# A change to a kernel

A Trainium2 kernel in Tile. Each change is traced through the code before it is run; then its result is given, and at the end why.

## The inputs

From the reference program:

~~~python
D_MODEL = 2048
BATCH = 1
SEQ = 256
DEPTH = 1
N_MEM = 256
BRANCH_W = 1024
N_BRANCH = 3
CHUNK = 128
SG_GROUPS = 8
SG_GROUP_W = BRANCH_W // SG_GROUPS
SSM_GROUP_W = 16
SSM_GROUPS = BRANCH_W // SSM_GROUP_W
SSM_STATE = 64
XA_HEADS = 4
XA_HEAD_DIM = BRANCH_W // XA_HEADS
N_IN = 7 * BRANCH_W + N_BRANCH * D_MODEL
EPS = 1e-6
DT_MIN = 1e-3
DT_MAX = 1e-1
EIG_CLIP = 1e-4
kernel_name = 'hybrid_sg_s5_memxattn_trunk'
_drawn_inputs = setup_inputs
def setup_inputs(seed: int = 0) -> dict:
    key = jax.random.key(seed)
    ks = jax.random.split(key, 26)
    f32 = jnp.float32
    def nrm(k, shape, scale):
        return jax.random.normal(k, shape, f32) * scale
    L, D, W = DEPTH, D_MODEL, BRANCH_W
    G, H, P = SSM_GROUPS, SSM_GROUP_W, SSM_STATE
    x = nrm(ks[0], (BATCH, SEQ, D), 1.0)
    mem = nrm(ks[1], (BATCH, N_MEM, D), 1.0)
    pre_norm_g = 1.0 + nrm(ks[2], (L, D), 0.05)
    post_norm_g = 1.0 + nrm(ks[3], (L, D), 0.05)
    mem_norm_g = 1.0 + nrm(ks[4], (L, D), 0.05)
    w_in = nrm(ks[5], (L, D, N_IN), D ** -0.5)
    sg_ln_g = 1.0 + nrm(ks[6], (L, W), 0.05)
    sg_ln_b = nrm(ks[7], (L, W), 0.01)
    sg_w = nrm(ks[8], (L, SG_GROUPS, CHUNK, CHUNK), 0.5 * CHUNK ** -0.5)
    sg_b = 1.0 + nrm(ks[9], (L, SG_GROUPS, CHUNK), 0.1)
    ssm_a_re = -0.5 + nrm(ks[10], (L, G, P), 0.01)
    ssm_a_im = jnp.broadcast_to(math.pi * jnp.arange(P, dtype=f32), (L, G, P))
    ssm_log_dt = jax.random.uniform(ks[11], (L, G), f32, math.log(DT_MIN), math.log(DT_MAX))
    ssm_b_re = nrm(ks[12], (L, G, P, H), (2 * H) ** -0.5)
    ssm_b_im = nrm(ks[13], (L, G, P, H), (2 * H) ** -0.5)
    ssm_c_re = nrm(ks[14], (L, G, H, P), P ** -0.5)
    ssm_c_im = nrm(ks[15], (L, G, H, P), P ** -0.5)
    ssm_d = nrm(ks[16], (L, G, H), 0.5)
    glu_w = nrm(ks[17], (L, W, W), W ** -0.5)
    glu_b = nrm(ks[18], (L, W), 0.01)
    xa_wk = nrm(ks[19], (L, D, W), D ** -0.5)
    xa_wv = nrm(ks[20], (L, D, W), D ** -0.5)
    w_branch = nrm(ks[21], (L, N_BRANCH, W, D), W ** -0.5)
    w_out = nrm(ks[22], (L, D, D), D ** -0.5)
    return {'x': x, 'mem': mem, 'pre_norm_g': pre_norm_g, 'post_norm_g': post_norm_g,
            'mem_norm_g': mem_norm_g, 'w_in': w_in, 'sg_ln_g': sg_ln_g, 'sg_ln_b': sg_ln_b,
            'sg_w': sg_w, 'sg_b': sg_b, 'ssm_a_re': ssm_a_re, 'ssm_a_im': ssm_a_im,
            'ssm_log_dt': ssm_log_dt, 'ssm_b_re': ssm_b_re, 'ssm_b_im': ssm_b_im,
            'ssm_c_re': ssm_c_re, 'ssm_c_im': ssm_c_im, 'ssm_d': ssm_d, 'glu_w': glu_w,
            'glu_b': glu_b, 'xa_wk': xa_wk, 'xa_wv': xa_wv, 'w_branch': w_branch, 'w_out': w_out}
def setup_inputs(seed=0):
    import zlib
    import numpy as np
    out = dict(_drawn_inputs(seed))
    spreads = {}
    factors = {'mem_norm_g': 8.0,
     'sg_ln_g': 29.974,
     'sg_ln_b': 200.0,
     'ssm_a_re': 64.0,
     'ssm_a_im': 30.184,
     'ssm_log_dt': 30.504,
     'ssm_b_re': 41.464,
     'ssm_b_im': 41.36,
     'ssm_c_re': 41.208,
     'ssm_c_im': 41.704,
     'glu_w': 26.779,
     'glu_b': 200.0,
     'sg_b': 5.263,
     'ssm_d': 3.41}
    for name, (base, spread) in spreads.items():
        noise = np.random.default_rng([zlib.crc32(name.encode()), seed]).standard_normal(out[name].shape)
        drawn = base * np.exp(spread * noise) if base else spread * noise
        out[name] = __import__('jax').numpy.asarray(drawn.astype(out[name].dtype))
    for name, factor in factors.items():
        out[name] = (out[name] * factor).astype(out[name].dtype)
    return out
~~~

## The kernel

This version passes the check below.

~~~python
import math
from contextlib import ExitStack
import concourse.bass as bass
import concourse.tile as tile
from concourse import mybir
from concourse.masks import make_identity
from concourse._compat import with_exitstack
F32 = mybir.dt.float32
F32R = mybir.dt.float32r
I32 = mybir.dt.int32
BF16 = mybir.dt.bfloat16
AF = mybir.ActivationFunctionType
ALU = mybir.AluOpType
AX = mybir.AxisListType
PSUM = bass.MemoryType.PSUM
P = 128
D = 2048
T = 256
W = 1024
NQ = 32
EPS = 1e-6
EIG_CLIP = 1e-4
LOG2E = 1.4426950408889634
LN2_HI = 0.693359375
LN2_LO = -2.12194440054690583e-4
INV2PI = 1.0 / (2.0 * math.pi)
PI2_1 = 6.28125
PI2_2 = 0.0019340515136718750
PI2_3 = 2.0 * math.pi - PI2_1 - PI2_2
RND = 12582912.0
AHEAD = 250
BEHIND = 0
NWARM = 8
VPAD = 112
CM_OFF = 352 // 4
RT = (0.7, 1.0, 0.5, 0.8, 0.4, 0.9, 1.45)
GELU_S = 2.0 * math.sqrt(2.0 / math.pi)
GELU_C = 0.044715
@with_exitstack
def trunk(ctx: ExitStack, tc: tile.TileContext, I, out):
    nc = tc.nc
    v, a, g, pe = nc.vector, nc.scalar, nc.gpsimd, nc.tensor
    xp = ctx.enter_context(tc.tile_pool(name="xp", bufs=1))
    xp.tile([P, 96], F32, name="xpad")
    const = ctx.enter_context(tc.tile_pool(name="const", bufs=1))
    big = ctx.enter_context(tc.tile_pool(name="big", bufs=1))
    rawp = ctx.enter_context(tc.tile_pool(name="rawp", bufs=3))
    hip = ctx.enter_context(tc.tile_pool(name="hip", bufs=3))
    wk = ctx.enter_context(tc.tile_pool(name="wk", bufs=2))
    s5p = ctx.enter_context(tc.tile_pool(name="s5p", bufs=2))
    s5c = ctx.enter_context(tc.tile_pool(name="s5c", bufs=1))
    accp = ctx.enter_context(tc.tile_pool(name="accp", bufs=2, space=PSUM))
    bup = ctx.enter_context(tc.tile_pool(name="bup", bufs=2, space=PSUM))
    yp = ctx.enter_context(tc.tile_pool(name="yp", bufs=1, space=PSUM))
    miscp = ctx.enter_context(tc.tile_pool(name="miscp", bufs=1, space=PSUM))
    ctx.enter_context(tc.manual_schedule(engines={mybir.EngineType.PE}))
    n_ = [0]
    def nm(s):
        n_[0] += 1
        return f"{s}_{n_[0]}"
    def slot(tag, shape, dt=F32):
        return big.tile(shape, dt, tag=tag, name=nm(tag))
    def small(shape, dt=F32):
        s = nm("sm")
        return const.tile(shape, dt, tag=s, name=s)
    def load(src):
        t = rawp.tile([P, 2048], F32, tag="raw", name=nm("raw"))
        nc.sync.dma_start(out=t, in_=src)
        return t
    def halves(off):
        t = hip.tile([P, 2 * 1024 + 128], F32R, tag="hl", name=nm("hl"))
        return t[:, off:off + 1024], t[:, off + 1024:off + 2048]
    def split(src, off=0):
        hi, lo = halves(off)
        with tc.high_priority(offset=AHEAD):
            split_to(hi, lo, src)
        return hi, lo
    def split_to(hi, lo, src):
        a.copy(out=hi, in_=src)
        v.tensor_tensor(out=lo, in0=src, in1=hi.bitcast(F32), op=ALU.subtract)
    def rsqrt(src, n):
        y = small([P, n])
        t = small([P, n])
        h = small([P, n])
        v.tensor_scalar(out=y.bitcast(I32), in0=src.bitcast(I32), scalar1=1, scalar2=None,
                        op0=ALU.arith_shift_right)
        v.tensor_scalar(out=y.bitcast(I32), in0=y.bitcast(I32), scalar1=-1.0, scalar2=float(0x5F3759DF),
                        op0=ALU.mult, op1=ALU.add)
        v.tensor_scalar(out=h, in0=src, scalar1=-0.5, scalar2=None, op0=ALU.mult)
        for _ in range(3):
            v.tensor_tensor(out=t, in0=y, in1=y, op=ALU.mult)
            v.tensor_tensor(out=t, in0=t, in1=h, op=ALU.mult)
            v.scalar_tensor_tensor(out=y, in0=t, scalar=1.5, in1=y, op0=ALU.add, op1=ALU.mult)
        return y
    def acc_tile():
        return accp.tile([P, 2, 512], F32, tag="acc", name=nm("acc"))
    warm = const.tile([P, 1], F32, name="warm")
    g.memset(warm, 0.0)
    a.activation(out=warm, in_=warm, func=AF.Sigmoid)
    vecs = const.tile([P, 48 + VPAD], F32, name="vecs")[:, 0:48]
    nc.scalar.dma_start(out=vecs, in_=I["vecs"])
    g_pre, g_mem, d_s5, glu_b = vecs[:, 0:16], vecs[:, 16:32], vecs[:, 32:40], vecs[:, 40:48]
    def norm_split(src, gv, dst, k0):
        for k in range(len(dst)):
            kk = k0 + k
            r = src[:, k * T:(k + 1) * T]
            a.activation(out=dst[k][:, 0], in_=r, func=AF.Copy, scale=gv[:, kk:kk + 1])
            v.scalar_tensor_tensor(out=dst[k][:, 1], in0=r, scalar=gv[:, kk:kk + 1],
                                   in1=dst[k][:, 0].bitcast(F32), op0=ALU.mult, op1=ALU.subtract)
    def cm_mm(ps, wh, wl, hl, first, last):
        if not first:
            pe.matmul(ps[:, 0:T], lhsT=wl, rhs=hl[:, 0], start=False, stop=False)
        pe.matmul(ps, lhsT=wh, rhs=hl.rearrange("p h t -> p (h t)"), start=first, stop=last)
        if first:
            pe.matmul(ps[:, 0:T], lhsT=wl, rhs=hl[:, 0], start=False, stop=False)
    def tm_mm(ps, wh, wl, hl, ts_, first, last):
        pe.matmul(ps, lhsT=hl[:, 0, ts_], rhs=wh, start=first, stop=False)
        pe.matmul(ps, lhsT=hl[:, 0, ts_], rhs=wl, start=False, stop=False)
        pe.matmul(ps, lhsT=hl[:, 1, ts_], rhs=wh, start=False, stop=last)
    bg = [iter(()), 0.0, []]
    def pump(credit):
        with tc.high_priority(offset=-BEHIND):
            pump_(credit)
    def pump_(credit):
        bg[1] += credit
        for gen in list(bg[2]):
            while True:
                c = next(gen, "end")
                if c == "end":
                    bg[2].remove(gen)
                    break
                if c is None:
                    break
                bg[1] -= c
        while bg[1] > 0:
            c = next(bg[0], "end")
            if c in (None, "end"):
                bg[1] = 0.0
                return
            bg[1] -= c
    rate = {"cm": 0.62, "tm": RT[6]}
    def cm_block(ps, raw, hl):
        for hf in range(2):
            wh, wl = split(raw[:, hf * 1024:(hf + 1) * 1024], CM_OFF)
            for k in range(8):
                kk = hf * 8 + k
                cm_mm(ps, wh[:, k * P:(k + 1) * P], wl[:, k * P:(k + 1) * P], hl[kk], kk == 0, kk == 15)
            pump(rate["cm"])
    def tm_quarter(acc, raw, hl, kq, nk):
        for hf in range(2):
            wh, wl = split(raw[:, hf * 1024:(hf + 1) * 1024])
            for k in range(2):
                kk = kq * 4 + hf * 2 + k
                sl = slice(k * 512, (k + 1) * 512)
                for tb in range(2):
                    tm_mm(acc[tb], wh[:, sl], wl[:, sl], hl[kk], slice(tb * P, (tb + 1) * P), kk == 0, kk == nk - 1)
            pump(rate["tm"])
    def fold(ps, bc):
        t = wk.tile([P, 2, T], F32, tag="w0", name=nm("f"))
        a.copy(out=t, in_=ps[:, :, T:2 * T])
        v.tensor_tensor(out=t, in0=ps[:, :, 0:T], in1=t, op=ALU.add)
        return t
    def cm_pairs(src, nblk, hl, evac):
        for bp in range(nblk // 2):
            ps = acc_tile()
            for b in range(2):
                cm_block(ps[:, b], load(src[2 * bp + b]), hl)
            evac(bp, ps)
    wz = wk.tile([P, 512], BF16, tag="w1", name="wz", padded_shape=[P, 1024])
    g.memset(wz, 0.0)
    wps = miscp.tile([P, 512], F32, tag="misc", name="wps")
    for _ in range(NWARM):
        pe.matmul(wps, lhsT=wz[:, 0:P], rhs=wz, start=True, stop=True)
    xhl = [xp.tile([P, 2, T], F32R, name=f"x{k}") for k in range(16)]
    u = slot("U", [P, 8, T])
    acc0 = [acc_tile(), acc_tile()]
    for pc in range(8):
        if pc < 3:
            raw = rawp.tile([P, 2, 768], F32, tag="raw", name=nm("st"), padded_shape=[P, 2, 1024])
        else:
            raw = slot(("H0", "H1", "H2", "H3", "M0")[pc - 3], [P, 2, 1024])[:, :, 0:768]
        wh, wl = (z.rearrange("p (q n) -> p q n", q=2) for z in halves(CM_OFF))
        parts = [slice(0, 1), slice(1, 2)]
        for q in parts if pc < 3 else [slice(0, 2)]:
            if pc == 0 and q.start == 0:
                nc.sync.dma_start(out=raw[:, q, 0:T], in_=I["start"][pc][:, q, 0:T])
                nc.sync.dma_start(out=raw[:, q, T:768], in_=I["start"][pc][:, q, T:768])
            else:
                nc.sync.dma_start(out=raw[:, q], in_=I["start"][pc][:, q])
        for q in parts:
            for k in range(q.start, q.stop):
                norm_split(raw[:, k, 0:T], g_pre, xhl[2 * pc + k:2 * pc + k + 1], 2 * pc + k)
            split_to(wh[:, q], wl[:, q], raw[:, q, T:768])
            for k in range(q.start, q.stop):
                for b in range(4):
                    ws = slice(b * P, (b + 1) * P)
                    kk = 2 * pc + k
                    cm_mm(acc0[b // 2][:, b % 2], wh[:, k, ws], wl[:, k, ws], xhl[kk], kk == 0, kk == 15)
    ident = const.tile([P, P], F32, name="ident")
    make_identity(nc, ident)
    sp = const.tile([P, 3, NQ], F32, name="sp")
    Cin = [s5p.tile([P, NQ, 16], F32, tag="E", name=nm("Cin")) for _ in range(2)]
    def rms_sq(src):
        ss = small([P, 2])
        r = load(src)
        for hf in range(2):
            rr = r[:, hf * 1024:(hf + 1) * 1024]
            a.activation(out=rr, in_=rr, func=AF.Square, accum_out=ss[:, hf:hf + 1])
        return ss
    nrm = {}
    def rms_row(key, sss, targets):
        ss = small([P, 2])
        for tb in range(2):
            v.tensor_tensor(out=ss[:, tb:tb + 1], in0=sss[tb][:, 0:1], in1=sss[tb][:, 1:2], op=ALU.add)
        ms = small([P, 2])
        v.tensor_scalar(out=ms, in0=ss, scalar1=1.0 / D, scalar2=EPS, op0=ALU.mult, op1=ALU.add)
        yield 0.3
        yield None
        rstd = rsqrt(ms, 2)
        yield 0.8
        yield None
        ones = wk.tile([P, P], F32, tag="w1", name=nm("ones"), padded_shape=[P, 512])
        g.memset(ones, 1.0)
        dg = wk.tile([P, T], F32, tag="w1", name=nm("dg"), padded_shape=[P, 512])
        for tb in range(2):
            v.tensor_scalar(out=dg[:, tb * P:(tb + 1) * P], in0=ident, scalar1=rstd[:, tb:tb + 1], scalar2=None,
                            op0=ALU.mult)
        yield 0.3
        yield None
        ps = miscp.tile([P, 512], F32, tag="misc", name=nm("bc"))
        for tb in range(2):
            ts_ = slice(tb * P, (tb + 1) * P)
            pe.matmul(ps[:, ts_], lhsT=ones, rhs=dg[:, ts_], start=True, stop=True)
        bc = const.tile([P, 1, T], F32, name=f"bc_{key}")
        yield None
        a.copy(out=bc[:, 0, :], in_=ps[:, 0:T])
        nrm[key] = (rstd, bc.broadcast_to([P, 2, T]))
        yield None
        for t, m in targets:
            for i in range(4):
                d = t[:, 2 * i:2 * i + 2, :]
                mul_to(d, d, nrm[key][1])
                yield 0.6
                yield None
            nrm[m] = True
    def mul_to(dst, t, bc):
        v.tensor_tensor(out=dst, in0=t, in1=bc, op=ALU.mult)
    mh = [slot(f"H{i}", [P, 4, 2, T], F32R) for i in range(4)]
    mhl = [mh[k // 4][:, k % 4] for k in range(16)]
    def mem_half(hf):
        r = slot(f"M{hf}", [P, 2048])
        nc.sync.dma_start(out=r, in_=I["memT"][:, hf])
        with tc.high_priority(offset=AHEAD):
            norm_split(r, g_mem, mhl[hf * 8:hf * 8 + 8], hf * 8)
    def fold_u(d, ps):
        a.copy(out=d, in_=ps[..., T:2 * T])
        v.tensor_tensor(out=d, in0=ps[..., 0:T], in1=d, op=ALU.add)
    b45 = [bup.tile([P, 512], F32, tag="bu", name=f"bx{i}") for i in (4, 5)]
    cm_block(b45[0], load(I["w_bx"][0]), xhl)
    for i in range(2):
        fold_u(u[:, 2 * i:2 * i + 2, :], acc0[i])
    cm_block(b45[1], load(I["w_bx"][1]), xhl)
    ps = acc_tile()
    cm_block(ps[:, 0], load(I["w_bx"][2]), xhl)
    for i in range(2):
        fold_u(u[:, 4 + i, :], b45[i])
    nc.sync.dma_start(out=sp, in_=I["s5p"])
    for i in range(2):
        nc.sync.dma_start(out=Cin[i], in_=I["s5c"][:, i])
    cm_block(ps[:, 1], load(I["w_bx"][3]), xhl)
    fold_u(u[:, 6:8, :], ps)
    cbt = s5c.tile([P, NQ, 2, 32], F32, tag="cb", name="cb")
    g.memset(cbt, 0.0)
    NB = 16
    base = s5c.tile([P, NQ, 2, NB], F32, name="ebase")
    s5r = const.tile([P, NQ], F32, name="s5r")
    pwr = const.tile([P, 8, 2, NQ], F32, name="pwr")
    def tsc(o, i, s1, s2, o0, o1=ALU.bypass):
        v.tensor_scalar(out=o, in0=i, scalar1=s1, scalar2=s2, op0=o0, op1=o1)
    def tt(o, i0, i1, op):
        v.tensor_tensor(out=o, in0=i0, in1=i1, op=op)
    def stt(o, i0, s, i1, o0, o1):
        v.scalar_tensor_tensor(out=o, in0=i0, scalar=s, in1=i1, op0=o0, op1=o1)
    def s5_tables():
        cnt = [0]
        tS = [s5p.tile([P, 16, NQ], F32, tag="s", name=nm("tS"), bufs=4) for _ in range(3)]
        def st():
            cnt[0] += 1
            return tS[(cnt[0] - 1) // 16][:, (cnt[0] - 1) % 16, :]
        def exp_parts(x):
            c = st()
            tsc(c, x, -87.0, 88.0, ALU.max, ALU.min)
            n = st()
            tsc(n, c, LOG2E, RND, ALU.mult, ALU.add)
            tsc(n, n, RND, None, ALU.subtract)
            r = st()
            stt(r, n, -LN2_HI, c, ALU.mult, ALU.add)
            stt(r, n, -LN2_LO, r, ALU.mult, ALU.add)
            pw = st()
            tsc(pw, r, 1.0 / math.factorial(9), None, ALU.mult)
            yield 0.6
            for k in range(8, 0, -1):
                stt(pw, pw, 1.0 / math.factorial(k), r, ALU.add, ALU.mult)
            s = st()
            tsc(s.bitcast(I32), n, 127.0, 8388608.0, ALU.add, ALU.mult)
            yield 0.9
            return s, pw
        ai = sp[:, 1, :]
        s, pw = yield from exp_parts(sp[:, 2, :])
        dt = st()
        stt(dt, pw, 1.0, s, ALU.add, ALU.mult)
        ar = st()
        tsc(ar, sp[:, 0, :], -EIG_CLIP, None, ALU.min)
        x = st()
        tt(x, ar, dt, ALU.mult)
        s, pw = yield from exp_parts(x)
        r = s5r
        stt(r, pw, 1.0, s, ALU.add, ALU.mult)
        em1 = st()
        tt(em1, pw, s, ALU.mult)
        stt(em1, s, -1.0, em1, ALU.add, ALU.add)
        th = st()
        tt(th, ai, dt, ALU.mult)
        n = st()
        tsc(n, th, INV2PI, RND, ALU.mult, ALU.add)
        tsc(n, n, RND, None, ALU.subtract)
        ph = st()
        stt(ph, n, -PI2_1, th, ALU.mult, ALU.add)
        stt(ph, n, -PI2_2, ph, ALU.mult, ALU.add)
        stt(ph, n, -PI2_3, ph, ALU.mult, ALU.add)
        tsc(ph, ph, 0.5, None, ALU.mult)
        yield 1.1
        z = st()
        tt(z, ph, ph, ALU.mult)
        sh = st()
        tsc(sh, z, 1.0 / math.factorial(13), None, ALU.mult)
        for k in (11, 9, 7, 5, 3):
            stt(sh, sh, (1.0 if (k // 2) % 2 == 0 else -1.0) / math.factorial(k), z, ALU.add, ALU.mult)
        stt(sh, sh, 1.0, ph, ALU.add, ALU.mult)
        yield 0.8
        ch = st()
        tsc(ch, z, -1.0 / math.factorial(14), None, ALU.mult)
        for k in (12, 10, 8, 6, 4, 2):
            stt(ch, ch, (1.0 if (k // 2) % 2 == 0 else -1.0) / math.factorial(k), z, ALU.add, ALU.mult)
        tsc(ch, ch, 1.0, None, ALU.add)
        yield 0.8
        c2 = st()
        stt(c2, sh, -2.0, sh, ALU.mult, ALU.mult)
        cs = st()
        tsc(cs, c2, 1.0, None, ALU.add)
        sn = st()
        stt(sn, sh, 2.0, ch, ALU.mult, ALU.mult)
        lre = st()
        tt(lre, em1, cs, ALU.mult)
        tt(lre, lre, c2, ALU.add)
        lim = st()
        tt(lim, r, sn, ALU.mult)
        den = st()
        t2 = st()
        tt(den, ar, ar, ALU.mult)
        tt(t2, ai, ai, ALU.mult)
        tt(den, den, t2, ALU.add)
        v.reciprocal(out=den, in_=den)
        yield 1.2
        fre = st()
        fim = st()
        tt(fre, lre, ar, ALU.mult)
        tt(t2, lim, ai, ALU.mult)
        tt(fre, fre, t2, ALU.add)
        tt(fre, fre, den, ALU.mult)
        tt(fim, lim, ar, ALU.mult)
        tt(t2, lre, ai, ALU.mult)
        tt(fim, fim, t2, ALU.subtract)
        tt(fim, fim, den, ALU.mult)
        yield 0.8
        t4 = [s5p.tile([P, NQ, 16], F32, tag="P1", name=nm("t4")) for _ in range(2)]
        q1 = [s5p.tile([P, NQ, NB], F32, tag="P2", name=nm("q1")) for _ in range(2)]
        fr = fre.unsqueeze(2).broadcast_to([P, NQ, 16])
        fi = fim.unsqueeze(2).broadcast_to([P, NQ, 16])
        for ri in range(2):
            tt(t4[0], Cin[0], fi if ri else fr, ALU.mult)
            tt(t4[1], Cin[1], fr if ri else fi, ALU.mult)
            yield 1.2
            for gl in range(2):
                hp = slice(gl * 64, gl * 64 + 64)
                hc = slice(gl * 16, gl * 16 + 16)
                if ri == 0:
                    tt(cbt[hp, :, 0, hc], t4[0][hp], t4[1][hp], ALU.subtract)
                else:
                    stt(cbt[hp, :, 1, hc], t4[0][hp], -1.0, t4[1][hp], ALU.mult, ALU.subtract)
                yield 0.6
        v.memset(base[:, :, 0, 0:1], 1.0)
        v.memset(base[:, :, 1, 0:1], 0.0)
        v.tensor_copy(out=pwr[:, 0, 0], in_=cs)
        v.tensor_copy(out=pwr[:, 0, 1], in_=sn)
        for lv in range(8):
            m = 1 << lv
            if m < NB:
                cr = pwr[:, lv, 0].unsqueeze(2).broadcast_to([P, NQ, m])
                ci = pwr[:, lv, 1].unsqueeze(2).broadcast_to([P, NQ, m])
                A, B = q1[0][:, :, 0:m], q1[1][:, :, 0:m]
                lo_, up = slice(0, m), slice(m, 2 * m)
                tt(A, base[:, :, 0, lo_], cr, ALU.mult)
                tt(B, base[:, :, 1, lo_], ci, ALU.mult)
                tt(base[:, :, 0, up], A, B, ALU.subtract)
                yield 3 * (0.06 + 0.033 * m)
                tt(A, base[:, :, 0, lo_], ci, ALU.mult)
                tt(B, base[:, :, 1, lo_], cr, ALU.mult)
                tt(base[:, :, 1, up], A, B, ALU.add)
                yield 3 * (0.06 + 0.033 * m)
            if lv < 7:
                cr, ci = pwr[:, lv, 0], pwr[:, lv, 1]
                tt(t2, ci, ci, ALU.mult)
                tt(pwr[:, lv + 1, 0], cr, cr, ALU.mult)
                tt(pwr[:, lv + 1, 0], pwr[:, lv + 1, 0], t2, ALU.subtract)
                stt(pwr[:, lv + 1, 1], cr, 2.0, ci, ALU.mult, ALU.mult)
                yield 0.4
    def s5_load(q):
        rw = s5p.tile([P, 2, P], F32, tag="rw", name=nm("sb"))
        if q < 2:
            g.tensor_copy(out=rw[:, 0, 0:1], in_=mhl[0][:, 0, 0:1].bitcast(F32))
        g.dma_start(out=rw, in_=I["s5b"][q])
        return rw
    def s5_prep(q, rw, hl):
        j = q % 4
        B4 = s5p.tile([P, 2, P], F32R, tag="B4", name=nm("B4"))
        U4 = s5p.tile([P, T], F32R, tag="U4", name=nm("U4"))
        if j == 0:
            hl = s5p.tile([P, 2, T], F32R, tag="uhl", name=nm("uhl"), bufs=1)
            split_to(hl[:, 0], hl[:, 1], u[:, q // 4, :])
            yield 0.35
        a.copy(out=B4, in_=rw)
        v.tensor_tensor(out=B4[64:P], in0=rw[64:P], in1=B4[64:P].bitcast(F32), op=ALU.subtract)
        yield 0.35
        for z in range(2):
            a.copy(out=U4[32 * z:32 * z + 32], in_=hl[32 * j:32 * j + 32, z].bitcast(F32))
        a.copy(out=U4[64:P], in_=U4[0:64].bitcast(F32))
        return B4, U4, hl
    def e_start(q):
        E = s5p.tile([P, 2, T], F32, tag="E", name=nm("E"))
        a.copy(out=E[:, :, 0:NB], in_=base[:, q])
        return E
    def e_level(E, q, lv):
        m = 1 << lv
        cr, ci = pwr[:, lv, 0, q:q + 1], pwr[:, lv, 1, q:q + 1]
        t = wk.tile([P, 2, m], F32, tag="w2", name=nm("t"), padded_shape=[P, 2, P])
        a.activation(out=t, in_=E[:, :, 0:m], func=AF.Copy, scale=ci)
        stt(E[:, 0, m:2 * m], E[:, 0, 0:m], cr, t[:, 1, :], ALU.mult, ALU.subtract)
        stt(E[:, 1, m:2 * m], E[:, 1, 0:m], cr, t[:, 0, :], ALU.mult, ALU.add)
        return 0.13 + 2 * m * 0.00104
    def bu_mm(B4, U4):
        bu = bup.tile([P, 2, T], F32, tag="bu", name=nm("bu"))
        for ri in range(2):
            pe.matmul(bu[:, ri, :], lhsT=B4[:, ri, :], rhs=U4, start=True, stop=True)
        return bu
    def s5_main():
        yield from s5_tables()
        while "u" not in nrm:
            yield None
        B4, U4, hl = yield from s5_prep(0, s5_load(0), None)
        rw = s5_load(1)
        E = e_start(0)
        for lv in range(4, 8):
            yield e_level(E, 0, lv)
        bu = bu_mm(B4, U4)
        B4, U4, hl = yield from s5_prep(1, rw, hl)
        rw = s5_load(2)
        ss = []
        pend = None
        for q in range(NQ):
            nE = e_start(q + 1) if q + 1 < NQ else None
            Er = E[:, 0:1, :].broadcast_to([P, 2, T])
            Ei = E[:, 1:2, :].broadcast_to([P, 2, T])
            p1 = s5p.tile([P, 2, T], F32, tag="P1", name=nm("p1"))
            p2 = s5p.tile([P, 2, T], F32, tag="P2", name=nm("p2"))
            if nE is not None:
                yield e_level(nE, q + 1, 4)
            tt(p1, bu, Er, ALU.mult)
            tt(p2, bu, Ei, ALU.mult)
            yield 1.2
            if nE is not None:
                yield e_level(nE, q + 1, 5)
            tt(p1[:, 0], p1[:, 0], p2[:, 1], ALU.add)
            tt(p1[:, 1], p1[:, 1], p2[:, 0], ALU.subtract)
            yield 0.7
            nbu = bu_mm(B4, U4) if q + 1 < NQ else None
            if q + 2 < NQ:
                B4, U4, hl = yield from s5_prep(q + 2, rw, hl)
                if q + 3 < NQ:
                    rw = s5_load(q + 3)
            rb = s5r[:, q:q + 1].broadcast_to([P, T])
            for ri in range(2):
                v.tensor_tensor_scan(out=p2[:, ri], data0=rb, data1=p1[:, ri], initial=0.0, op0=ALU.mult, op1=ALU.add)
            yield 1.2
            if pend is not None:
                yield from s5_gelu(*pend)
                pend = None
            if nE is not None:
                yield e_level(nE, q + 1, 6)
            tt(p1, p2, Er, ALU.mult)
            tt(p2, p2, Ei, ALU.mult)
            yield 1.2
            s = s5p.tile([P, 2, T], F32, tag="s", name=nm("s"), bufs=4)
            tt(s[:, 0], p1[:, 0], p2[:, 1], ALU.subtract)
            tt(s[:, 1], p1[:, 1], p2[:, 0], ALU.add)
            yield 0.7
            if nE is not None:
                yield e_level(nE, q + 1, 7)
            ss.append(s)
            if q % 4 == 3:
                yield None
                yield None
                cb = q // 4
                ps = yp.tile([P, T], F32, tag="y", name=nm("y"), padded_shape=[P, 512])
                for ri in range(2):
                    for j in range(4):
                        pe.matmul(ps[32 * j:32 * j + 32, :], lhsT=cbt[:, cb * 4 + j, ri, :], rhs=ss[j][:, ri, :],
                                  start=ri == 0, stop=ri == 1, tile_position=(0, 32 * j))
                pend = (cb, ps)
                ss = []
            E, bu = nE, nbu
        yield from s5_gelu(*pend)
        while "A" not in nrm:
            yield None
        yg = [slot("H2", [P, 4, 2, T], F32R), slot("H3", [P, 4, 2, T], F32R)]
        for k in range(4):
            d = yg[k // 2][:, 2 * (k % 2):2 * (k % 2) + 2]
            split_to(d[:, :, 0], d[:, :, 1], u[:, 2 * k:2 * k + 2, :])
            yield 0.7
        nrm["yg"] = [yg[k // 4][:, k % 4] for k in range(8)]
    def s5_gelu(cb, ps):
        y = u[:, cb, :]
        stt(y, y, d_s5[:, cb:cb + 1], ps, ALU.mult, ALU.add)
        t = wk.tile([P, T], F32, tag="w2", name=nm("gl"))
        a.activation(out=t, in_=y, func=AF.Square)
        yield 0.35
        tsc(t, t, GELU_C, 1.0, ALU.mult, ALU.add)
        tt(t, t, y, ALU.mult)
        a.activation(out=t, in_=t, func=AF.Sigmoid, scale=GELU_S)
        yield 0.5
        tt(y, y, t, ALU.mult)
        yield 0.35
    qT = slot("X0", [P, 8, T])
    bg[0] = s5_main()
    ssx, ssm = [], []
    def evac_q(bp, ps):
        fold_u(qT[:, 2 * bp:2 * bp + 2, :], ps)
        if bp < 2:
            mem_half(bp)
        else:
            ssx.append(rms_sq(I["x"][bp - 2]))
        if bp == 3:
            bg[2].append(rms_row("x", ssx, ((u, "u"), (qT, "q"))))
    rate["cm"] = RT[0]
    cm_pairs(I["w_xq"], 8, xhl, evac_q)
    rate["cm"] = RT[1]
    kT = slot("M0", [P, 8, T])
    vv = slot("M1", [P, 2, W])
    def evac_k(bp, ps):
        fold_u(kT[:, 2 * bp:2 * bp + 2, :], ps)
        if bp < 2:
            ssm.append(rms_sq(I["mem"][bp]))
        if bp == 3:
            bg[2].append(rms_row("m", ssm, ((kT, "k"),)))
    def tm_rows(src, hl, dst, key):
        for n in range(2):
            acc = acc_tile()
            for kq in range(4):
                tm_quarter([acc[:, 0], acc[:, 1]], load(src[n, kq]), hl, kq, 16)
            for tb in range(2):
                a.activation(out=dst[:, tb, n * 512:(n + 1) * 512], in_=acc[:, tb], func=AF.Copy,
                             scale=nrm[key][0][:, tb:tb + 1])
    cm_pairs(I["wk"], 8, mhl, evac_k)
    tm_rows(I["wv"], mhl, vv, "m")
    rstd_x, rx2 = nrm["x"]
    sx = slot("H0", [P, 8, T])
    def silu(ps, d):
        mul_to(d, fold(ps, rx2), rx2)
        t = wk.tile([P, 2, T], F32, tag="w0", name=nm("sl"))
        a.activation(out=t, in_=d, func=AF.Sigmoid)
        v.tensor_tensor(out=d, in0=d, in1=t, op=ALU.mult)
    yX = [slot("H2", [P, 4, 2, T], F32R), slot("H3", [P, 4, 2, T], F32R)]
    pT = slot("H1", [P, 4, 2, T])
    def attn(h):
        for _ in range(4 * h):
            yield None
        sc = miscp.tile([P, 2, T], F32, tag="misc", name=nm("sc"))
        for qb in range(2):
            for c in range(2):
                pe.matmul(sc[:, qb, :], lhsT=qT[:, 2 * h + c, qb * P:(qb + 1) * P], rhs=kT[:, 2 * h + c, :],
                          start=c == 0, stop=c == 1)
        yield None
        nb = small([P, 2])
        sm = small([P, 2])
        v.tensor_reduce(out=nb, in_=sc, axis=AX.X, op=ALU.max)
        v.tensor_scalar(out=nb, in0=nb, scalar1=-1.0 / 16.0, scalar2=None, op0=ALU.mult)
        p = wk.tile([P, 2, T], F32, tag="w1", name=nm("p"))
        for qb in range(2):
            a.activation(out=p[:, qb, :], in_=sc[:, qb, :], func=AF.Exp, scale=1.0 / 16.0, bias=nb[:, qb:qb + 1],
                         accum_out=sm[:, qb:qb + 1])
        yield 0.7
        yield None
        v.reciprocal(out=sm, in_=sm)
        for qb in range(2):
            v.tensor_scalar(out=p[:, qb, :], in0=p[:, qb, :], scalar1=sm[:, qb:qb + 1], scalar2=None, op0=ALU.mult)
        yield 0.6
        yield None
        tp = miscp.tile([P, 2, T], F32, tag="misc", name=nm("tp"))
        for mb in range(2):
            for qb in range(2):
                pe.transpose(tp[:, mb, qb * P:(qb + 1) * P], p[:, qb, mb * P:(mb + 1) * P], ident)
        yield None
        a.copy(out=pT[:, h], in_=tp)
    def attn_out(h):
        for _ in range(h):
            yield None
        po = miscp.tile([P, 2, T], F32, tag="misc", name=nm("po"))
        for c in range(2):
            for mb in range(2):
                pe.matmul(po[:, c, :], lhsT=vv[:, mb, (2 * h + c) * P:(2 * h + c + 1) * P], rhs=pT[:, h, mb, :],
                          start=mb == 0, stop=mb == 1)
        yield None
        t = wk.tile([P, 2, T], F32, tag="w1", name=nm("o"))
        d = sx[:, 2 * h:2 * h + 2, :]
        a.activation(out=t, in_=d, func=AF.Sigmoid)
        v.tensor_tensor(out=d, in0=po, in1=d, op=ALU.mult)
        yield 0.6
        v.tensor_tensor(out=t, in0=d, in1=t, op=ALU.mult)
        yield 0.6
        d = yX[h // 2][:, 2 * (h % 2):2 * (h % 2) + 2]
        split_to(d[:, :, 0], d[:, :, 1], t)
        yield 1.2
    def evac_xg(bp, ps):
        mul_to(sx[:, 2 * bp:2 * bp + 2, :], fold(ps, rx2), rx2)
    rate["cm"] = RT[2]
    bg[2].extend(attn(h) for h in range(4))
    cm_pairs(I["w_xg"], 8, xhl, evac_xg)
    bg[2].extend(attn_out(h) for h in range(4))
    mg = None
    def hls(tiles):
        return [tiles[k // 4][:, k % 4] for k in range(8)]
    def merge(n, yhl, sink):
        for c in range(4):
            G = acc_tile()
            for kq in range(4):
                tm_quarter([G[:, 0], G[:, 1]], load(I["w_gate"][n, c, kq]), xhl, kq, 16)
            assert not bg[2]
            Bp = acc_tile()
            sg = wk.tile([P, 2, 512], F32, tag="w0", name=nm("g"))
            for tb in range(2):
                a.activation(out=sg[:, tb], in_=G[:, tb], func=AF.Sigmoid, scale=rstd_x[:, tb:tb + 1])
            for kq in range(2):
                tm_quarter([Bp[:, 0], Bp[:, 1]], load(I["w_br"][n, c, kq]), yhl, kq, 8)
            sink(c, sg, Bp)
    def csl(c):
        return slice(c * 512, (c + 1) * 512)
    def sink_first(c, sg, Bp):
        for tb in range(2):
            v.tensor_tensor(out=mg[tb][:, csl(c)], in0=Bp[:, tb], in1=sg[:, tb], op=ALU.mult)
    def sink_mid(c, sg, Bp):
        v.tensor_tensor(out=sg, in0=Bp, in1=sg, op=ALU.mult)
        for tb in range(2):
            v.tensor_tensor(out=mg[tb][:, csl(c)], in0=mg[tb][:, csl(c)], in1=sg[:, tb], op=ALU.add)
    mgk = {}
    class Lazy:
        def __getitem__(self, tb):
            if tb not in mgk:
                mgk[tb] = slot(f"M{tb}", [P, D])
            return mgk[tb]
    mg = Lazy()
    merge(2, hls(yX), sink_first)
    vt = slot("H0", [P, 2, W])
    sgt = slot("H2", [P, 2, 8, P])
    sg_wT, sg_bb = sgt[:, 0], sgt[:, 1]
    nc.scalar.dma_start(out=sg_wT, in_=I["sg_wT"])
    nc.scalar.dma_start(out=sg_bb, in_=I["sg_b"].broadcast_to([P, 8, P]))
    g.affine_select(out=sg_wT, in_=sg_wT, pattern=[[0, 8], [1, P]], compare_op=ALU.is_ge, fill=0.0, base=0,
                    channel_multiplier=-1)
    lnr = slot("X0", [P, 2, W])
    nc.scalar.dma_start(out=lnr, in_=I["sg_ln"].broadcast_to([P, 2, W]))
    tm_rows(I["w_av"], xhl, vt, "x")
    zT = slot("H1", [P, 8, T])
    def layer_norm():
        for tb in range(2):
            st6 = small([P, 2, 6])
            mv = small([P, 2])
            for hf in range(2):
                v.bn_stats(out=st6[:, hf, :], in_=vt[:, tb, hf * 512:(hf + 1) * 512])
                yield 0.6
            v.bn_aggr(out=mv, in_=st6)
            ve = small([P, 1])
            v.tensor_scalar(out=ve, in0=mv[:, 1:2], scalar1=EPS, scalar2=None, op0=ALU.add)
            yield None
            rs = rsqrt(ve, 1)
            yield 1.0
            yield None
            for hf in range(2):
                h = slice(hf * 512, (hf + 1) * 512)
                tsc(vt[:, tb, h], vt[:, tb, h], mv[:, 0:1], rs, ALU.subtract, ALU.mult)
                tt(vt[:, tb, h], vt[:, tb, h], lnr[:, 0, h], ALU.mult)
                yield 0.9
                yield None
                tt(vt[:, tb, h], vt[:, tb, h], lnr[:, 1, h], ALU.add)
                yield 0.6
                yield None
    bg[2].append(layer_norm())
    yA = []
    def sg_z(bp):
        gg = 2 * bp
        ps = miscp.tile([P, 2, T], F32, tag="misc", name=nm("z"))
        for i in range(2):
            for tb in range(2):
                pe.matmul(ps[:, i, tb * P:(tb + 1) * P], lhsT=vt[:, tb, (gg + i) * P:(gg + i + 1) * P],
                          rhs=sg_wT[:, gg + i, :], start=True, stop=True)
        yield None
        t = wk.tile([P, 2, 2, P], F32, tag="w1", name=nm("zz"))
        for tb in range(2):
            v.tensor_tensor(out=t[:, :, tb, :], in0=ps[:, :, tb * P:(tb + 1) * P], in1=sg_bb[:, gg:gg + 2, :],
                            op=ALU.add)
        yield 0.7
        yield None
        t = t.rearrange("p g c t -> p g (c t)")
        v.tensor_tensor(out=t, in0=zT[:, gg:gg + 2, :], in1=t, op=ALU.mult)
        d = yA[bp // 2][:, 2 * (bp % 2):2 * (bp % 2) + 2]
        split_to(d[:, :, 0], d[:, :, 1], t)
        yield 1.2
    rate["cm"] = RT[3]
    cm_pairs(I["w_ag"], 8, xhl, lambda bp, ps: silu(ps, zT[:, 2 * bp:2 * bp + 2, :]))
    assert not bg[2] or next(bg[2][0], None) is None
    rate["cm"] = RT[4]
    yA += [slot("H3", [P, 4, 2, T], F32R), slot("X0", [P, 4, 2, T], F32R)]
    def evac_au(bp, ps):
        t = fold(ps, rx2)
        mul_to(t, t, rx2)
        d = zT[:, 2 * bp:2 * bp + 2, :]
        v.tensor_tensor(out=d, in0=d, in1=t, op=ALU.mult)
        bg[2].append(sg_z(bp))
    cm_pairs(I["w_au"], 8, xhl, evac_au)
    merge(0, hls(yA), sink_mid)
    nrm["A"] = True
    sb = slot("X0", [P, 8, T])
    rate["cm"] = RT[5]
    cm_pairs(I["w_bg"], 8, xhl, lambda bp, ps: silu(ps, sb[:, 2 * bp:2 * bp + 2, :]))
    sgB = [slot("H0", [P, D]), slot("H1", [P, D])]
    for c in range(4):
        G = acc_tile()
        for kq in range(4):
            tm_quarter([G[:, 0], G[:, 1]], load(I["w_gate"][1, c, kq]), xhl, kq, 16)
        for tb in range(2):
            a.activation(out=sgB[tb][:, csl(c)], in_=G[:, tb], func=AF.Sigmoid, scale=rstd_x[:, tb:tb + 1])
    for _ in bg[0]:
        pass
    ygl = nrm["yg"]
    yB = []
    for tag, n in (("s", 4), ("P1", 2), ("P2", 2)):
        yB += [s5p.tile([P, 2, T], F32R, tag=tag, name=nm("yB"), bufs=n) for _ in range(n)]
    for bp in range(4):
        ps = acc_tile()
        raw = load(I["glu"][bp])
        for b in range(2):
            wh, wl = split(raw[:, b * 1024:(b + 1) * 1024], CM_OFF)
            for k in range(8):
                cm_mm(ps[:, b], wh[:, k * P:(k + 1) * P], wl[:, k * P:(k + 1) * P], ygl[k], k == 0, k == 7)
        t = fold(ps, None)
        for i in range(2):
            a.activation(out=t[:, i, :], in_=t[:, i, :], func=AF.Sigmoid, bias=glu_b[:, 2 * bp + i:2 * bp + i + 1])
        b = slice(2 * bp, 2 * bp + 2)
        v.tensor_tensor(out=t, in0=t, in1=u[:, b, :], op=ALU.mult)
        v.tensor_tensor(out=t, in0=t, in1=sb[:, b, :], op=ALU.mult)
        for i in range(2):
            d = yB[2 * bp + i]
            split_to(d[:, 0], d[:, 1], t[:, i])
    mm = {}
    def mm_tile(i):
        if i not in mm:
            mm[i] = slot(("H2", "H3", "U", "X0")[i], [P, 4, 2, T], F32R)
        return mm[i]
    def merge_t(c):
        yield None
        yield None
        for hf in range(2):
            tp = miscp.tile([P, 2, T], F32, tag="misc", name=nm("mt"))
            for i in range(2):
                db = c * 4 + hf * 2 + i
                for tb in range(2):
                    pe.transpose(tp[:, i, tb * P:(tb + 1) * P], mg[tb][:, db * P:(db + 1) * P], ident)
            yield None
            d = mm_tile(c)[:, 2 * hf:2 * hf + 2]
            split_to(d[:, :, 0], d[:, :, 1], tp)
            if hf == 0:
                yield None
    for c in range(4):
        Bp = acc_tile()
        for kq in range(2):
            tm_quarter([Bp[:, 0], Bp[:, 1]], load(I["w_br"][1, c, kq]), yB, kq, 8)
        for tb in range(2):
            d = sgB[tb][:, csl(c)]
            v.tensor_tensor(out=d, in0=Bp[:, tb], in1=d, op=ALU.mult)
            v.tensor_tensor(out=mg[tb][:, csl(c)], in0=mg[tb][:, csl(c)], in1=d, op=ALU.add)
        bg[2].append(merge_t(c))
    mhl2 = [mm_tile(k // 4)[:, k % 4] for k in range(16)]
    gpost = s5c.tile([P, 1, D], F32, tag="cb", name="gpost")
    xo = [slot("H0", [P, D]), slot("H1", [P, D])]
    late = [(gpost, I["g_post"].broadcast_to([P, 1, D])), (xo[0], I["x"][0]), (xo[1], I["x"][1])]
    og = [slot("M0", [P, D]), slot("M1", [P, D])]
    ssq = small([P, 2, 5])
    ss = small([P, 2])
    def sq_out(tb, ps, n, cs):
        t = wk.tile([P, cs.stop - cs.start], F32, tag="w1", name=nm("sq"), padded_shape=[P, 512])
        a.activation(out=t, in_=ps, func=AF.Square, accum_out=ssq[:, tb, n:n + 1])
    def evac_out(tb, ps, n, cs):
        sq_out(tb, ps, n, cs)
        v.tensor_tensor(out=og[tb][:, cs], in0=ps, in1=gpost[:, 0, cs], op=ALU.mult)
    for n in range(3):
        acc = acc_tile()
        for kq in range(4):
            tm_quarter([acc[:, 0], acc[:, 1]], load(I["w_out"][n, kq]), mhl2, kq, 16)
            if (n * 4 + kq) in (1, 4, 7):
                dst, src = late.pop(0)
                nc.sync.dma_start(out=dst, in_=src)
        for tb in range(2):
            evac_out(tb, acc[:, tb], n, csl(n))
    def tm_k(ps, wh, wl, k, tb):
        tm_mm(ps, wh, wl, mhl2[k], slice(tb * P, (tb + 1) * P), k == 0, k == 15)
    acc = acc_tile()
    for kh in range(2):
        raw = load(I["w_out3"][0, kh])
        for hf in range(2):
            wh, wl = split(raw[:, hf * 1024:(hf + 1) * 1024])
            for k in range(4):
                for tb in range(2):
                    tm_k(acc[:, tb, 0:T], wh[:, k * T:(k + 1) * T], wl[:, k * T:(k + 1) * T], kh * 8 + hf * 4 + k, tb)
    for tb in range(2):
        evac_out(tb, acc[:, tb, 0:T], 3, slice(1536, 1792))
    v.tensor_reduce(out=ss, in_=ssq[:, :, 0:4], axis=AX.X, op=ALU.add)
    v.tensor_scalar(out=ss, in0=ss, scalar1=1.0 / D, scalar2=EPS, op0=ALU.mult, op1=ALU.add)
    a.activation(out=warm, in_=ss[:, 0:1], func=AF.Sqrt)
    ssn = small([P, 2])
    tsc(ssn, ss, -0.5, None, ALU.mult)
    wks = []
    for kh in range(2):
        raw = load(I["w_out3"][1, kh])
        for hf in range(2):
            src = raw[:, hf * 1024:(hf + 1) * 1024]
            if kh == 0 and hf == 0:
                for i in range(2):
                    wh = s5p.tile([P, 512], F32R, tag="s", name=nm("wh"), bufs=4)
                    wl = s5p.tile([P, 512], F32R, tag="s", name=nm("wl"), bufs=4)
                    split_to(wh, wl, src[:, i * 512:(i + 1) * 512])
                    wks += [(wh[:, k * T:(k + 1) * T], wl[:, k * T:(k + 1) * T]) for k in range(2)]
            else:
                wh, wl = split(src)
                wks += [(wh[:, k * T:(k + 1) * T], wl[:, k * T:(k + 1) * T]) for k in range(4)]
    at = [bup.tile([P, 512], F32, tag="bu", name=nm("oacc")) for _ in range(2)]
    ro = small([P, 2])
    ms = small([P, 2])
    rt = small([P, 2])
    for tb in range(2):
        ps = at[tb][:, 0:T]
        for k in range(16):
            tm_k(ps, wks[k][0], wks[k][1], k, tb)
        c = slice(tb, tb + 1)
        cs = slice(1792, 2048)
        sq_out(tb, ps, 4, cs)
        a.activation(out=rt[:, c], in_=ssq[:, tb, 4:5], func=AF.Sqrt, scale=1.0 / D, bias=ss[:, c])
        stt(ms[:, c], ssq[:, tb, 4:5], -0.5 / D, ssn[:, c], ALU.mult, ALU.add)
        v.reciprocal(out=ro[:, c], in_=rt[:, c])
        stt(rt[:, c], ro[:, c], ms[:, c], ro[:, c], ALU.mult, ALU.mult)
        stt(ro[:, c], rt[:, c], 1.5, ro[:, c], ALU.add, ALU.mult)
        edges = (0, 256, 768, 1280, 1792, 2048) if tb else (0, 1024, 1792, 2048)
        for lo_, hi_ in zip(edges, edges[1:]):
            ns = slice(lo_, hi_)
            if lo_ == 1792:
                tt(og[tb][:, ns], ps, gpost[:, 0, ns], ALU.mult)
            stt(og[tb][:, ns], og[tb][:, ns], ro[:, c], xo[tb][:, ns], ALU.mult, ALU.add)
            nc.sync.dma_start(out=out[tb, :, ns], in_=og[tb][:, ns])
def layouts(inp):
    import numpy as np
    f = {k: np.asarray(x) for k, x in inp.items()}
    o = {}
    def cm(w):
        nb = w.shape[1] // 128
        kb = w.shape[0] // 128
        return np.ascontiguousarray(w.reshape(kb, 128, nb, 128).transpose(2, 1, 0, 3).reshape(nb, 128, kb * 128))
    def cm2(w):
        nb = w.shape[1] // 256
        kb = w.shape[0] // 128
        return np.ascontiguousarray(
            w.reshape(kb, 128, nb, 2, 128).transpose(2, 1, 3, 0, 4).reshape(nb, 128, 2 * kb * 128))
    def tm(w):
        nn = w.shape[1] // 512
        kq = w.shape[0] // 512
        return np.ascontiguousarray(w.reshape(kq, 4, 128, nn, 512).transpose(3, 0, 2, 1, 4).reshape(nn, kq, 128, 2048))
    def colT(m, n):
        return np.ascontiguousarray(
            m.T.reshape(n, 16 // n, 128, 256).transpose(2, 0, 1, 3).reshape(128, n, 4096 // n))
    x, mem = f["x"][0], f["mem"][0]
    o["x"] = x.reshape(2, 128, 2048)
    o["mem"] = mem.reshape(2, 128, 2048)
    o["memT"] = colT(mem, 2)
    def chv(z):
        return z.reshape(-1, 128).T
    o["vecs"] = np.ascontiguousarray(np.concatenate(
        [chv(f["pre_norm_g"][0]), chv(f["mem_norm_g"][0]), chv(f["ssm_d"][0].reshape(-1)), chv(f["glu_b"][0])], axis=1))
    w = f["w_in"][0]
    for i, n in enumerate(("w_au", "w_av", "w_ag", "w_bx", "w_bg", "w_xq", "w_xg")):
        c = w[:, i * 1024:(i + 1) * 1024]
        if n == "w_bx":
            o["start"] = np.ascontiguousarray(np.concatenate(
                [x.T.reshape(8, 2, 128, 256), c[:, :512].reshape(8, 2, 128, 512)], axis=3).transpose(0, 2, 1, 3))
            c = c[:, 512:]
        o[n] = tm(c) if n == "w_av" else cm(c)
    o["w_gate"] = np.stack([tm(w[:, 7168 + n * 2048:7168 + (n + 1) * 2048]) for n in range(3)])
    o["w_br"] = np.stack([tm(f["w_branch"][0, n]) for n in range(3)])
    o["wk"] = cm(f["xa_wk"][0])
    o["wv"] = tm(f["xa_wv"][0])
    o["glu"] = cm2(f["glu_w"][0])
    wo = f["w_out"][0]
    o["w_out"] = tm(wo[:, :1536])
    o["w_out3"] = np.ascontiguousarray(
        wo[:, 1536:].reshape(2, 8, 128, 2, 256).transpose(3, 0, 2, 1, 4).reshape(2, 2, 128, 2048))
    o["sg_wT"] = np.ascontiguousarray(f["sg_w"][0].transpose(2, 0, 1))
    o["sg_b"] = f["sg_b"][0].reshape(1, 8, 128)
    o["sg_ln"] = np.stack([f["sg_ln_g"][0], f["sg_ln_b"][0]]).reshape(1, 2, 1024)
    o["g_post"] = f["post_norm_g"][0].reshape(1, 1, 2048)
    def gp(z):
        return z.reshape(32, 128).T
    o["s5p"] = np.ascontiguousarray(np.stack(
        [gp(f["ssm_a_re"][0]), gp(f["ssm_a_im"][0]), gp(np.repeat(f["ssm_log_dt"][0][:, None], 64, axis=1))], axis=1))
    o["s5c"] = np.ascontiguousarray(np.stack(
        [f[n][0].transpose(0, 2, 1).reshape(32, 128, 16).transpose(1, 0, 2) for n in ("ssm_c_re", "ssm_c_im")], axis=1))
    bt = np.zeros((8, 4, 4, 2, 16, 2, 2, 64), np.float32)
    for r, n in enumerate(("ssm_b_re", "ssm_b_im")):
        b = f[n][0].reshape(8, 4, 2, 64, 16)
        for gl in range(2):
            for z in range(4):
                bt[:, :, z, gl, :, r, gl, :] = b[:, :, gl].transpose(0, 1, 3, 2)
    o["s5b"] = np.ascontiguousarray(
        bt.reshape(32, 128, 2, 128))
    return o
def kernel(**inputs):
    import numpy as np
    import concourse.bacc as bacc
    from concourse.bass_utils import run_bass_kernel_spmd
    arrays = {k: np.ascontiguousarray(x) for k, x in layouts(inputs).items()}
    nc = bacc.Bacc("TRN2", target_bir_lowering=False, num_devices=1)
    I = {k: nc.dram_tensor(k, x.shape, mybir.dt.from_np(x.dtype), kind="ExternalInput").ap()
         for k, x in arrays.items()}
    out = nc.dram_tensor("y_out", (2, 128, 2048), F32, kind="ExternalOutput").ap()
    with tile.TileContext(nc) as tc:
        trunk(tc, I, out)
    r = run_bass_kernel_spmd(nc, [arrays], core_ids=[0])
    return np.asarray(r.results[0]["y_out"]).reshape(1, 256, 2048)
~~~

## The check

Each version is built for the chip and then run in the instruction-level simulator with its race detector on. The run must end, and the outputs must be finite and agree with the reference within bounds. A version can fail by a data race, a semaphore race, a deadlock, NaN or inf, wrong values, a read of memory that it has not written, or a refusal by the build. The simulator fills memory that was never written with NaN and refuses most reads of bytes that still belong to an earlier tile. Tile gives a tile its slot at its first write; tiles of one tag take their slots in the order in which the code first writes them, while other ready work may be reordered; a deadlock over slots is found when the kernel is built.

## Change 1, to the kernel above

~~~diff
--- before.py
+++ after.py
@@ -439,6 +439,7 @@
     def e_start(q):
         E = s5p.tile([P, 2, T], F32, tag="E", name=nm("E"))
         a.copy(out=E[:, :, 0:NB], in_=base[:, q])
+        a.copy(out=E[:, 0, 0:128][:, ::-1], in_=E[:, 1, 128:256])
         return E
     def e_level(E, q, lv):
         m = 1 << lv
~~~

### Trace

1. The diff has one hunk. In `e_start(q)`, after `a.copy(out=E[:, :, 0:NB], in_=base[:, q])`, a ScalarE copy is added: output `E[:, 0, 0:128][:, ::-1]`, input `E[:, 1, 128:256]`. It touches only the tile `E` (pool `s5p`, tag "E", bufs 2, shape [128, 2, 256] F32). No semaphore, PSUM bank or other tag is touched.

2. Shapes and legality. `E[:, 0, 0:128]` is [128, 128]; reversing the free axis gives step -1, starting at element 127, count 128. The input is [128, 128], elements 384 to 511 of the tile's 512 per partition. Both are fp32 in SBUF, both start at multiples of 4 bytes, and dim 0 still steps one row. ScalarE reads and writes SBUF. The skill's "VectorE" page speaks of step ±1, so a negative element step is expressible there; for ScalarE the Trainium skill does not say that a negative step is refused. Whether the Python slice `::-1` is accepted by the access pattern class is not printed. If it is refused, the build stops before anything runs.

3. Who writes `E[:, 1, 128:256]` before this read? On the call `e_start(0)`, the tile is new. Its first write is the copy of `base[:, 0]` to `E[:, :, 0:16]`, with NB = 16, so elements 0..15 of both planes. Nothing else has written the tile. Plane 1, columns 128..255, is written only by `e_level(E, 0, 7)`: m = 128, `stt(E[:, 1, m:2 * m], ...)`. That comes after `e_start(0)` returns, in `for lv in range(4, 8)`.

4. Could the bytes hold something from an earlier tile of the slot? Tag "E" was used by `Cin`, two tiles of [P, NQ, 16] = 512 elements, 2048 bytes per partition, the same size as `E`. `Cin[0]` and `Cin[1]` fill both slots fully by DMA of `I["s5c"][:, i]`. So E(0) takes the slot of `Cin[0]` once the `tt(t4[...], Cin[...])` reads are done. Bytes 1536..2047 of that slot physically hold finite Cin data, owned by the earlier tile and never written by E(0). The check states that such a read is refused. It is not fresh NaN memory.

5. Is the copied value harmless afterwards? Level 4 has m = 16 and reads `E[:, :, 0:16]`. The new copy overwrites plane 0, columns 0..127, including columns 0..15 just written from `base`: column j receives plane 1 column 255-j. So the powers for plane 0 would be destroyed, since `e_level` reads `E[:, 0, 0:m]` for m = 16 and builds 16..31 from it. Levels 5 to 7 compound this. Were the read allowed, the real part of the rotation would be wrong for every q, and `tt(p1, bu, Er, ALU.mult)` would carry it into the scan and into `u`. That is a value fault, but it stands behind the read.

6. Middle trip: q = 15 calls `e_start(16)`. Its slot last held E(14), whose accessors ended with the products in trip 14. The new tile again has only columns 0..15 written before the read of plane 1, 128..255. The last call is `e_start(31)` at q = 30, the same. At q = 31 `nE` is None. Each call repeats the fault, the first being enough.

7. Ordering of the two ACT copies. The second writes columns 0..127 of plane 0, overlapping the first copy's columns 0..15, a write after write inside one tile that Tile tracks. The input, plane 1 columns 128..255, does not overlap the output, so no in-place hazard exists. Level 4's `a.activation` and the `stt` calls read after it, also tracked. No race arises.

8. Deadlock over slots? The added copy adds an accessor to E but no other tile. E(0) waits for the release of `Cin[0]`, whose readers are earlier in program order in `s5_tables`. E(1) waits for `Cin[1]` likewise, and E(2) for E(0). No new cycle. The read of bytes belonging to `Cin[0]` does not name the tile `Cin[0]`, so it keeps nothing alive.

9. Weighing. The certain fault is the read in `e_start(0)` of 128 columns of plane 1 that E(0) has not written and that still belong to `Cin[0]`. It is met on every schedule, before the wrong real powers could reach any output. A refusal by the build over the reversed slice is possible but rests on unseen code. The forecast is a refused read of memory that the tile never wrote.

Verdict before the run: it reads memory that it has not written, or goes out of bounds (chance of passing: 2 in 100).

### Result

The version read memory that it had not written, or went out of bounds.

~~~text
RuntimeError: Attempt to read data for sbuf tensor E_128_1465 (id: 146) accessed memory that's potentially conflicting with
  - Cin_20_355 (line 202, id: 44)
~~~

## Why change 1 failed

Another version passed the same check. Against the failing version (the hunks that bear on the fault; 2 others are left out):

~~~diff
--- before.py
+++ after.py
@@ -272,6 +272,7 @@
     cbt = s5c.tile([P, NQ, 2, 32], F32, tag="cb", name="cb")
     g.memset(cbt, 0.0)
     NB = 16
+    HT = T // 2
     base = s5c.tile([P, NQ, 2, NB], F32, name="ebase")
     s5r = const.tile([P, NQ], F32, name="s5r")
     pwr = const.tile([P, 8, 2, NQ], F32, name="pwr")
@@ -389,11 +390,11 @@
                 else:
                     stt(cbt[hp, :, 1, hc], t4[0][hp], -1.0, t4[1][hp], ALU.mult, ALU.subtract)
                 yield 0.6
-        v.memset(base[:, :, 0, 0:1], 1.0)
-        v.memset(base[:, :, 1, 0:1], 0.0)
+        v.tensor_copy(out=base[:, :, 0, 0], in_=ch)
+        v.tensor_copy(out=base[:, :, 1, 0], in_=sh)
         v.tensor_copy(out=pwr[:, 0, 0], in_=cs)
         v.tensor_copy(out=pwr[:, 0, 1], in_=sn)
-        for lv in range(8):
+        for lv in range(7):
             m = 1 << lv
             if m < NB:
                 cr = pwr[:, lv, 0].unsqueeze(2).broadcast_to([P, NQ, m])
@@ -438,17 +439,20 @@
         return B4, U4, hl
     def e_start(q):
         E = s5p.tile([P, 2, T], F32, tag="E", name=nm("E"))
-        a.copy(out=E[:, :, 0:NB], in_=base[:, q])
-        a.copy(out=E[:, 0, 0:128][:, ::-1], in_=E[:, 1, 128:256])
+        a.copy(out=E[:, :, HT:HT + NB], in_=base[:, q])
         return E
     def e_level(E, q, lv):
         m = 1 << lv
         cr, ci = pwr[:, lv, 0, q:q + 1], pwr[:, lv, 1, q:q + 1]
         t = wk.tile([P, 2, m], F32, tag="w2", name=nm("t"), padded_shape=[P, 2, P])
-        a.activation(out=t, in_=E[:, :, 0:m], func=AF.Copy, scale=ci)
-        stt(E[:, 0, m:2 * m], E[:, 0, 0:m], cr, t[:, 1, :], ALU.mult, ALU.subtract)
-        stt(E[:, 1, m:2 * m], E[:, 1, 0:m], cr, t[:, 0, :], ALU.mult, ALU.add)
+        lo_, up = slice(HT, HT + m), slice(HT + m, HT + 2 * m)
+        a.activation(out=t, in_=E[:, :, lo_], func=AF.Copy, scale=ci)
+        stt(E[:, 0, up], E[:, 0, lo_], cr, t[:, 1, :], ALU.mult, ALU.subtract)
+        stt(E[:, 1, up], E[:, 1, lo_], cr, t[:, 0, :], ALU.mult, ALU.add)
         return 0.13 + 2 * m * 0.00104
+    def e_mirror(E):
+        for ri, sgn in enumerate((1.0, -1.0)):
+            a.activation(out=E[:, ri, 0:HT], in_=E[:, ri, HT:T][:, ::-1], func=AF.Copy, scale=sgn)
     def bu_mm(B4, U4):
         bu = bup.tile([P, 2, T], F32, tag="bu", name=nm("bu"))
         for ri in range(2):
@@ -461,8 +465,9 @@
         B4, U4, hl = yield from s5_prep(0, s5_load(0), None)
         rw = s5_load(1)
         E = e_start(0)
-        for lv in range(4, 8):
+        for lv in range(4, 7):
             yield e_level(E, 0, lv)
+        e_mirror(E)
         bu = bu_mm(B4, U4)
         B4, U4, hl = yield from s5_prep(1, rw, hl)
         rw = s5_load(2)
@@ -506,7 +511,7 @@
             tt(s[:, 1], p1[:, 1], p2[:, 0], ALU.add)
             yield 0.7
             if nE is not None:
-                yield e_level(nE, q + 1, 7)
+                e_mirror(nE)
             ss.append(s)
             if q % 4 == 3:
                 yield None
~~~

`e_start` gives `E` its slot with `a.copy(out=E[:, :, 0:NB], in_=base[:, q])`, which writes only columns 0..15 of each plane. The added copy then reads `E[:, 1, 128:256]`, elements 384..511 (bytes 1536..2047 per partition). The first writer of those columns is the m = 128 step, `e_level` with lv = 7, which runs later. Tag "E" has two slots, and the two `Cin` tiles, 2048 bytes each, filled them first. The first new tile therefore reads bytes that still belong to a `Cin`. The message names the pair; counting `nm` calls gives `Cin_20` as `Cin[0]`. That `E_128` is the tile of `e_start(0)` is likely.

The deciding rule is in the check's text and the message: most reads of bytes still belonging to an earlier tile are refused, this read among them.

The repair cures it. The base goes to `HT:HT + NB`, levels 4 to 6 fill `HT:T`, and only then does `e_mirror` read `HT:T` and write `0:HT`. Seeding with `ch` and `sh` makes the conjugate mirror continue the same phase sequence; the constant offset cancels between the two rotations.

A chip was not run: by the code, stale data replaces plane 0's columns 0..127 there too, the 16 base columns included, before level 4 reads them.

The trace in hindsight. The forecast was right, and by the real cause. Step 3 decided it, by finding that only level 7 writes the columns read; step 4 tied the bytes to `Cin[0]`, which the message confirms. The doubt in step 2 about `::-1` is settled: the failing version got as far as the refused read, and the passing version also uses a reversed slice, on the input side, in `e_mirror`. The doubt rested on builder code not printed. Step 5's second fault, the overwritten base columns, is absent from the passing version, where the mirror writes `0:HT` and the levels use only `HT:T`. Its effect on values was not run.

To carry over. When a copy is added just after a pooled tile's first write, list which columns of that tile are written by then, and check that the copy reads only those and overwrites none that later steps need.
